# A change to a kernel

A Trainium2 kernel in Tile for eight cores. Each change is traced through the code before it is run; then its result is given, and at the end why.

## The inputs

From the reference program:

~~~python
D_MODEL = 1024
BATCH = 1
SEQ = 512
DEPTH = 2
N_HEADS = 16
HEAD_DIM = D_MODEL // N_HEADS
N_KV_HEADS = 4
GROUP = N_HEADS // N_KV_HEADS
ROT_DIM = HEAD_DIM // 4
ROPE_THETA = 500000.0
WINDOW = 128
BLOCK = 128
CONV_WIDTH = D_MODEL
CONV_K = 3
D_FF = -(-8 * D_MODEL // (3 * 256)) * 256
Q_W = N_HEADS * HEAD_DIM
KV_W = N_KV_HEADS * HEAD_DIM
IN_COLS = Q_W + 2 * KV_W + 3 * CONV_WIDTH + 2 * D_MODEL
RMS_EPS = 1e-6
NEG_INF = -1e30
kernel_name = "hybrid_gated_swa_shortconv_encoder"
_drawn_inputs = setup_float32
def setup_float32(seed: int = 0) -> dict:
    key = jax.random.key(0)
    ks = jax.random.split(key, 16)
    f32 = jnp.float32
    def nrm(k, shape, fan_in):
        return jax.random.normal(k, shape, f32) * (fan_in ** -0.5)
    def gain(k):
        return 1.0 + 0.05 * jax.random.normal(k, (DEPTH, D_MODEL), f32)
    return {
        "x": jax.random.normal(ks[0], (BATCH, SEQ, D_MODEL), f32),
        "g_pre_mix": gain(ks[1]),
        "w_in": nrm(ks[2], (DEPTH, D_MODEL, IN_COLS), D_MODEL),
        "attn_sink": 0.5 * jax.random.normal(ks[3], (DEPTH, N_HEADS), f32),
        "conv_w": nrm(ks[4], (DEPTH, CONV_K, CONV_WIDTH), CONV_K),
        "w_attn_proj": nrm(ks[5], (DEPTH, Q_W, D_MODEL), Q_W),
        "w_conv_proj": nrm(ks[6], (DEPTH, CONV_WIDTH, D_MODEL), CONV_WIDTH),
        "w_out": nrm(ks[7], (DEPTH, D_MODEL, D_MODEL), D_MODEL),
        "g_post_mix": gain(ks[8]),
        "g_pre_ffn": gain(ks[9]),
        "w_gate": nrm(ks[10], (DEPTH, D_MODEL, D_FF), D_MODEL),
        "w_up": nrm(ks[11], (DEPTH, D_MODEL, D_FF), D_MODEL),
        "w_down": nrm(ks[12], (DEPTH, D_FF, D_MODEL), D_FF),
        "g_post_ffn": gain(ks[13]),
    }
def setup_float32(seed=0):
    import zlib
    import numpy as np
    out = dict(_drawn_inputs(seed))
    spreads = {}
    factors = {'attn_sink': 8.0}
    for name, (base, spread) in spreads.items():
        noise = np.random.default_rng([zlib.crc32(name.encode()), seed]).standard_normal(out[name].shape)
        drawn = base * np.exp(spread * noise) if base else spread * noise
        out[name] = __import__('jax').numpy.asarray(drawn.astype(out[name].dtype))
    for name, factor in factors.items():
        out[name] = (out[name] * factor).astype(out[name].dtype)
    return out
def setup_inputs():
    return {k: jnp.asarray(v).astype(jnp.bfloat16) for k, v in setup_float32(0).items()}
~~~

## The kernel

This version passes the check below. Parts that the changes do not touch are left out, as marked.

~~~python
import re
import numpy as np
import ml_dtypes
from concourse import bass, mybir
_CORES = ("core_a", "core_b", "hbm")
AF = mybir.ActivationFunctionType
OP = mybir.AluOpType
BF = mybir.dt.bfloat16
F32 = mybir.dt.float32
I32 = mybir.dt.int32
G8 = [list(range(8))]
D = 1024
SEQ = 512
CH = 2
CW = SEQ // CH
NB = CW // 128
EPS = 1e-6
FK = 22
NF = 352
def input_shard_spec():
    c = _CORES
    return {
        "x": (None, None, c),
        "g_pre_mix": (None, c),
        "g_post_mix": (None, c),
        "g_pre_ffn": (None, c),
        "g_post_ffn": (None, c),
        "attn_sink": (None, c),
        "conv_w": (None, None, c),
        "w_attn_proj": (None, None, c),
        "w_conv_proj": (None, None, c),
        "w_out": (None, None, c),
        "w_gate": (None, None, c),
        "w_up": (None, None, c),
        "w_down": (None, None, c),
    }
def _consts():
    ident = np.eye(128, dtype=np.float32)
    i = np.arange(128)
    mask_prev = np.where(i[None, :] >= i[:, None], 0.0, -1e30)
    mask_next = np.where(i[None, :] <= i[:, None], 0.0, -1e30)
    swap = np.zeros((128, 128), np.float32)
    for h in range(2):
        for j in range(8):
            a, b = h * 64 + j, h * 64 + j + 8
            swap[a, b] = swap[b, a] = 1.0
    id2 = np.concatenate([np.eye(64), np.eye(64)], axis=1)
    sw2 = np.concatenate([swap[:64, :64], swap[:64, :64]], axis=1)
    dup = np.concatenate([np.concatenate([id2, sw2], axis=1), np.zeros((64, 256))], axis=0)
    return np.concatenate([ident, mask_prev, mask_next, swap, dup], axis=1).astype(ml_dtypes.bfloat16)
def _rope():
    pos = np.arange(SEQ, dtype=np.float32)
    ang = np.stack([pos * np.float32(500000.0 ** (-(2.0 * j) / 16.0)) for j in range(8)])
    cos = np.concatenate([np.cos(ang), np.cos(ang)])
    sin = np.concatenate([np.sin(ang), -np.sin(ang)])
    return np.concatenate([cos, sin], axis=1).astype(ml_dtypes.bfloat16)
NUDGE = {}
class Plan:
    LAT = {"PE": 0.2, "DVE": 0.13, "ACT": 0.15, "POOL": 0.13, "SP": 0.0}
    ENGINES = ("PE", "DVE", "ACT", "POOL", "SP")
    TICK = 3.4133
    PHASE = 1.73
    SHARED = "kv kv_0 q q_0 qkv rc rs kp kr vt vn xr xn1 xn3 xn4 xy xbc xR".split()
    bias = 8.0
    def __init__(self, slots):
        self.ops = []
        self.at = {}
        self.slots = slots
        self.filler = None
    def add(self, name, eng, dur, deps, emit, alloc=None, uses=(), dma=None, follows=()):
        assert name not in self.at, name
        self.at[name] = len(self.ops)
        m = re.match(r"(?:send[a-z]+)?([01i])([01])(.*)", name)
        lead = bool(m) and (m.group(2) == "0" or m.group(3) in self.SHARED)
        choice = dur if isinstance(dur, dict) else {eng: dur}
        self.ops.append(
            dict(
                name=name,
                choice=choice,
                two=isinstance(dur, dict),
                deps=list(deps),
                emit=emit,
                alloc=[] if alloc is None else (alloc if isinstance(alloc, list) else [alloc]),
                uses=list(uses),
                dma=dma,
                follows=list(follows),
                lead=lead,
            )
        )
    def prepare(self):
        ops = self.ops
        n = len(ops)
        self.pred = pred = [[self.at[d] for d in o["deps"]] for o in ops]
        self.maker = maker = {k: i for i, o in enumerate(ops) for _, k in o["alloc"]}
        self.users = {k: 0 for k in maker}
        for i, o in enumerate(ops):
            for k in o["uses"]:
                self.users[k] += 1
                if maker[k] not in pred[i]:
                    pred[i].append(maker[k])
        self.head = [[self.at[d] for d in o["follows"]] for o in ops]
        self.tail = [[] for _ in ops]
        self.succ = [[] for _ in ops]
        for i in range(n):
            for j in pred[i]:
                self.succ[j].append(i)
            for j in self.head[i]:
                self.tail[j].append(i)
        self.prio = prio = [0.0] * n
        left = [len(s) for s in self.succ]
        todo = [i for i in range(n) if not left[i]]
        while todo:
            i = todo.pop()
# ... lines 114 to 119 left out
            for j in pred[i]:
                left[j] -= 1
                if not left[j]:
                    todo.append(j)
    def order(self, nudge=()):
        ops, pred, succ, head, tail, maker = self.ops, self.pred, self.succ, self.head, self.tail, self.maker
        n = len(ops)
        prio = [p + self.bias * o["lead"] for p, o in zip(self.prio, ops)]
        for i, d in nudge:
            prio[i] += d
        missing = [len(p) + len(q) for p, q in zip(pred, head)]
        ready = {i: 0.0 for i in range(n) if not missing[i]}
        free = dict.fromkeys(self.ENGINES, 0.0)
        held = {c: [[0.0, None] for _ in range(k)] for c, k in self.slots.items()}
# ... lines 134 to 140 left out
        TICK, PHASE = self.TICK, self.PHASE
        def rate(k):
            if k not in streak:
                if cols.get(k - 1, 0.0) >= 3060:
                    streak[k] = rate_streak(k - 1) + 1
                else:
                    streak[k] = 0
            return (0.000833, 0.000417)[1] if streak[k] == 1 else (0.000833 if streak[k] == 0 else 0.000513)
        def rate_streak(k):
            rate(k)
            return streak[k]
        def matmul(t, c):
            while c > 0:
                k = int((t + PHASE) / TICK)
                r = rate(k)
                room = (k + 1) * TICK - PHASE - t
                m = min(c, room / r + 1e-6)
                cols[k] = cols.get(k, 0.0) + m
                t += m * r
                c -= m
            return t
        out = []
        for _ in range(n):
# ... lines 164 to 185 left out
            if e == "PE":
                gap = t - free["PE"]
                if self.filler and gap > 0.5:
# ... lines 189 to 192 left out
                    )
                    if f is not None:
                        g = free["PE"] + 0.05
                        while True:
# ... lines 197 to 206 left out
            x = fin + self.LAT[e]
            if o["dma"] is not None:
                s = max(fifo, t + {"POOL": 0.37, "SP": 1.2}[e])
                fifo = s + o["dma"]
# ... lines 211 to 222 left out
            for j in succ[i] + tail[i]:
                missing[j] -= 1
                if not missing[j]:
                    ready[j] = max([end[p] for p in pred[j]] + [begun[p] for p in head[j]])
            out.append((t, i, e))
# ... lines 228 to 234 left out
def kernel(tc, ins, outs):
    nc = tc.nc
    V, A, PE, SP = nc.vector, nc.scalar, nc.tensor, nc.sync
    ET = mybir.EngineType
# ... lines 239 to 242 left out
    T = {}
# ... lines 244 to 249 left out
    ):
        pid = SP.partition_id()
        def zt(key):
            t = T[key] = pz.tile([128, 2 * CW], F32, name="z")
            return t
        def st(key):
            t = T[key] = ps.tile([128, 512], F32, name="S")
            return t
        def mt(key):
            t = T[key] = pm.tile([128, CW], F32, name="sm")
            return t
        def wk(key, shape, dt, name, bufs=1):
            t = T[key] = work.tile(shape, dt, name=name, bufs=bufs)
            return t
        xin = keep.tile([128, 4, 128], BF, name="xin")
        cdram = nc.inline_tensor(_consts(), name="consts")
        cst = keep.tile([128, 768], BF, name="cst")
        rope = nc.inline_tensor(_rope(), name="rope")
        tab = keep.tile([128, 2, SEQ], BF, name="tab")
        ident = cst[:, 0:128]
        maskp = cst[:, 128:256]
        maskn = cst[:, 256:384]
        swap = cst[:, 384:512]
        id2 = cst[0:64, 512:640]
        sw2 = cst[0:64, 640:768]
        cos = tab[:, 0, :]
        sin = tab[:, 1, :]
        gv0 = keep.tile([2, 128], BF, name="gv0")
        gv = keep.tile([8, 128], BF, name="gv")
        gp1 = keep.tile([1, 4, 128], BF, name="gp1")
        sk1 = keep.tile([1, 4], BF, name="sk1")
        gt0 = keep.tile([128, 2], F32, name="gt0")
        gt = keep.tile([128, 8], F32, name="gt")
        gpost = keep.tile([128, 4, 128], F32, name="gpost")
        onesb = keep.tile([1, 128], BF, name="onesb")
        identf = keep.tile([128, 128], F32R, name="identf")
        sink = keep.tile([128, 4], F32, name="sink")
        nsink = keep.tile([128, 4], F32, name="nsink")
        xR = [keep.tile([128, NB, 128], F32R, name=f"xR{c}") for c in range(CH)]
        fill = keep.tile([128, 256], BF, name="fill")
        taps = keep.tile([128, 2, 3, 128], BF, name="taps")
        win = ins["w_in"]
        kvo = (pid // 2) * 64
        col = {
            "q": pid * 128,
            "k": kvo + 1024,
            "v": kvo + 1280,
            "cb": pid * 128 + 1536,
            "cc": pid * 128 + 2560,
            "cx": pid * 128 + 3584,
            "ga": pid * 128 + 4608,
            "gb": pid * 128 + 5632,
        }
        W = [dict(), dict()]
        for l in range(2):
            for n in ("q", "kv", "cc", "cx", "cb", "ga", "gb", "w_conv_proj", "w_attn_proj", "w_out"):
                W[l][n] = keep.tile([128, 8, 128], BF, name=f"w{l}{n}")
            for n in ("w_gate", "w_up"):
                W[l][n] = keep.tile([128, 8, NF], BF, name=f"w{l}{n}")
            W[l]["w_down"] = keep.tile([128, FK, 128], BF, name=f"w{l}down")
        def pieces(l, n, parts):
            def cut(dur, dst, src):
                step = 8 // parts
                return [
                    (dur / parts, dst[:, i * step : (i + 1) * step, :], src[:, i * step : (i + 1) * step, :])
                    for i in range(parts)
                ]
            if n in col:
                width = 64 if n in ("k", "v") else 128
                t = W[l]["kv"] if width == 64 else W[l][n]
                o = 64 if n == "v" else 0
                return cut(
# ... lines 322 to 341 left out
        def load(l, n, after, parts=1, depth=2):
            for i, (dur, dst, s) in enumerate(pieces(l, n, parts)):
                name = f"load{l}{n}{i}"
                def emit(dst=dst, s=s, prev=load.queue[-depth : 1 - depth]):
                    d = SP.dma_start(out=dst, in_=s)
                    for a in prev + after:
                        tc.add_manual_dep(
                            d.ins,
                            last[a].ins.name,
                            mybir.DependencyInfo(mybir.DependencyClass.Sync, mybir.DependencyReason.DATA),
                            reason="pace",
                        )
                    return d
# ... lines 355 to 357 left out
        load.queue = []
        last = {}
        def loaded(l, n):
            names = [o["name"] for o in plan.ops if o["name"].startswith(f"load{l}{n}") and o["name"][len(f"load{l}{n}"):].isdigit()]
            assert names, n
            return names
        bufs = {}
        for l in range(2):
            for c in range(CH):
                for n in ("x", "y", "o", "v", "m", "f"):
# ... lines 368 to 370 left out
                    else:
                        bufs[n, l, c] = bufs[n, 0, c] if l else keep.tile([128, k, CW], BF, name=f"r{n}{c}")
                for n in ("xs", "ms", "ys", "fs"):
                    bufs[n, l, c] = keep.tile([128, NB, 8, 2], F32, name=f"r{n}{l}{c}")
                    T[n, l, c] = keep.tile([128, NB, 2], F32, name=f"s{n}{l}{c}")
# ... lines 376 to 379 left out
        with tc.collective(replica_groups=G8, shared_outs=[b[:] for b in uniq], sems=n_sems) as cc:
            sems = list(cc.sems)
            def send_now(dst, src, pattern):
                s = sems.pop(0)
                inc = cc.remote_dma_broadcast_einops(
                    dst, src, remote_sem=s, repeat=pattern, sizes={"a": 16} if "a b" in pattern else None
                )
                return cc.wait_inc(s, inc, acquire=[dst])
            ROWS = "R (a b) c -> S (R a) b c"
            def send(name, deps, dst, src, pattern=ROWS, dur=1.456):
                add(name, "POOL", 0.37, deps, lambda: send_now(dst(), src(), pattern), dma=dur)
            def dve(name, dur, deps, f, **k):
                add(name, "DVE", dur, deps, f, **k)
            def act(name, dur, deps, f, **k):
                add(name, "ACT", dur, deps, f, **k)
            def pe(name, dur, deps, f, **k):
                add(name, "PE", dur, deps, f, **k)
            def rsqrt(k, recv):
                l, c, n = recv
                def red():
                    ms = wk(k + "ms", [128, NB], F32, "ms" + k[1:])
                    return V.tensor_reduce(
                        ms[:],
                        bufs[n, l, c][:].rearrange("p b r e -> p b (r e)"),
                        axis=mybir.AxisListType.X,
                        op=OP.add,
                    )
                dve(k + "r", 0.1, [f"send{n}{l}{c}"], red)
                def seed():
                    w = wk(k + "w", [128, NB], F32, "nw" + k[1:])
                    return V.tensor_scalar(
                        w[:].bitcast(I32),
                        T[k + "ms"][:].bitcast(I32),
                        -0.5,
                        float(0x5F3759DF),
                        op0=OP.mult,
                        op1=OP.add,
                    )
                def hh():
                    h = wk(k + "h", [128, NB], F32, "nh" + k[1:])
                    for b in range(NB):
                        w = T[k + "w"][:, b : b + 1]
                        r = V.scalar_tensor_tensor(
                            h[:, b : b + 1], w, T[k + "ms"][:, b : b + 1], w, op0=OP.mult, op1=OP.mult
                        )
                    return r
                def qq():
                    q = wk(k + "q", [128, NB], F32, "nq" + k[1:])
                    return V.scalar_tensor_tensor(
                        q[:], T[k + "h"][:], -10.0 / 3.0, T[k + "h"][:], op0=OP.add, op1=OP.mult
                    )
                def fin():
                    y = wk(k + "y", [128, NB], F32R, "ny" + k[1:])
                    return V.scalar_tensor_tensor(
                        y[:], T[k + "q"][:], 5.0, T[k + "w"][:], op0=OP.add, op1=OP.mult
                    )
# ... lines 436 to 441 left out
                def bc():
                    p = mt(k + "pb")
                    for b in range(NB):
                        i = PE.matmul(
                            p[:, b * 128 : (b + 1) * 128],
                            T[k + "y"][:, b : b + 1].broadcast_to([128, 128]),
                            identf[:],
                            start=True,
                            stop=True,
                        )
                    return i
# ... lines 453 to 468 left out
            def sums(k, src, scale, depss, n, l, c, uses=()):
                S = T[n, l, c]
# ... lines 471 to 500 left out
                def tr():
                    p = st(k + "xt")
                    for b in range(NB):
                        i = PE.matmul(p[:, b * 128 : (b + 1) * 128], src(b), idn, start=True, stop=True)
                    return i
# ... lines 506 to 565 left out
            def rows(t):
                return t[:, 0:CW].rearrange("p (b c) -> p b c", b=NB)
# ... lines 568 to 571 left out
                def pg():
                    t = wk(k + "pg", [128, NB, 128], F32, "pg" + k[1:])
                    return V.tensor_tensor(
                        t[:], rows(T[p]), gpost[:, gi, :].unsqueeze(1).broadcast_to([128, NB, 128]), op=OP.mult
                    )
                dve(k + "pg", 0.335, [f"gpost{gi // 2}", p, k + "s0", k + "s1"], pg, uses=[p])
                for b in range(NB):
                    def up(b=b):
                        if nxt is None and b == 0:
                            wk(k + "xo", [128, NB, 128], BF, "xo" + k[1:])
                        dst = xR[c] if nxt is not None else T[k + "xo"]
                        return V.scalar_tensor_tensor(
                            dst[:, b, :],
                            T[k + "pg"][:, b, :],
                            T[k + "y"][:, b : b + 1].bitcast(F32),
                            xR[c][:, b, :].bitcast(F32),
                            op0=OP.mult,
                            op1=OP.add,
                        )
# ... lines 591 to 601 left out
                        def store(b=b):
                            row = c * CW + b * 128
                            return SP.dma_start(
                                out=out[0, row : row + 128, :], in_=T["out", c][:, b, :, :].rearrange("p r c -> p (r c)")
                            )
# ... lines 607 to 612 left out
            def gain(n, l):
                return (gt0 if n == "pre_mix" else gt)[:, l : l + 1]
            def sp(name, dur, f, deps=()):
                add(name, "SP", 0.38, deps, f, dma=dur, follows=load.queue[-1:])
                load.queue.append(name)
            def ones():
                V.memset(fill[:], 0.0)
                return V.memset(onesb[:], 1.0)
            dve("fill0", 0.2, [], ones)
            def act0():
                A.activation(wk("act0", [1, 128], BF, "act0")[:], onesb[:], AF.Tanh)
                return A.dma_start(out=gv0[:], in_=ins["g_pre_mix"][:, :])
# ... lines 625 to 627 left out
            dve("init", 0.14, ["id"], lambda: V.tensor_copy(identf[:], ident))
            def sums0():
                for l in range(2):
                    for c in range(CH):
                        for n in ("xs", "ms", "ys", "fs"):
                            r = V.memset(T[n, l, c][:, :, 1:2], EPS / 8 * 64.0 / 9.0)
                return r
            dve("sums0", 0.2, [], sums0)
            def g_pe0():
                p = mt("pg0")
                return PE.matmul(p[:, 0:2], gv0[:], ident[0:2, 0:2], start=True, stop=True)
            pe("g_pe0", 2, ["act0", "id"], g_pe0, alloc=("pm", "pg0"))
            dve("gt0", 0.1, [], lambda: V.tensor_copy(gt0[:], T["pg0"][:, 0:2]), uses=["pg0"])
            def g_pe():
                p = mt("pg")
                return PE.matmul(p[:, 0:8], gv[:], ident[0:8, 0:8], start=True, stop=True)
            pe("g_pe", 8, ["gvl0", "gvl1", "id"], g_pe, alloc=("pm", "pg"))
            dve("gt", 0.1, [], lambda: V.tensor_copy(gt[:], T["pg"][:, 0:8]), uses=["pg"])
            def mk_taps():
                for l in range(2):
                    for i in range(3):
                        r = V.tensor_scalar(taps[:, l, i, :], ident, gt[:, 2 + 3 * l + i : 3 + 3 * l + i], None, op0=OP.mult)
                return r
            dve("taps", 1.0, ["gt"], mk_taps)
            for h in range(2):
                def gp_pe(h=h):
                    p = st(f"pg{h + 1}")
                    return PE.matmul(
                        p[:, 0:256],
                        onesb[:],
                        gp1[:, 2 * h : 2 * h + 2, :].rearrange("o l c -> o (l c)"),
                        start=True,
                        stop=True,
                    )
# ... lines 662 to 674 left out
                )
            def sk_pe():
                p = mt("psk")
                return PE.matmul(p[:, 0:4], onesb[:], sk1[:], start=True, stop=True)
            pe("sk_pe", 4, ["skl", "fill0"], sk_pe, alloc=("pm", "psk"))
            def sk():
                V.tensor_copy(sink[:], T["psk"][:, 0:4])
                return V.tensor_scalar(nsink[:], T["psk"][:, 0:4], -1.0, None, op0=OP.mult)
            dve("sink", 0.2, [], sk, uses=["psk"])
            def tab0():
                V.memset(tab[:, 0, :], 1.0)
                return V.memset(tab[:, 1, :], 0.0)
# ... lines 687 to 698 left out
            def held(f):
                def g():
                    d = f()
                    for a in ("i0xg", "i1xg"):
                        tc.add_manual_dep(
                            d.ins,
                            last[a].ins.name,
                            mybir.DependencyInfo(mybir.DependencyClass.Sync, mybir.DependencyReason.DATA),
                            reason="pace",
                        )
                    return d
                return g
# ... lines 711 to 751 left out
            def window(g):
                return max(0, g - 1), min(3, g + 1) + 1
            def layer(l):
                kr, vn, uu = f"{l}kr", f"{l}vn", f"{l}u"
                def shared():
                    wk(kr, [128, SEQ], BF, "kr")
                    wk(vn, [128, 4, 64], BF, "Vn")
                    u = wk(uu, [128, SEQ + 2], BF, "u")
                    V.memset(u[:, 0:1], 0.0)
                    return V.memset(u[:, SEQ + 1 : SEQ + 2], 0.0)
                dve(f"sh{l}", 0.14, ["01osb", "00cw", "01cw"] if l else [], shared)
                for c in range(CH):
                    first_half(l, c, kr, vn, uu)
                for c in range(CH):
                    second_half(l, c)
            def first_half(l, c, kr, vn, uu):
# ... lines 768 to 792 left out
                def R():
                    return T[k + "xR"]
                def qkv():
                    return V.tensor_tensor(
                        wk(k + "qkv", [128, 2, CW], BF, "qkv" + k[1:])[:],
                        T[k + "b0"][:].rearrange("p (h c) -> p h c", h=2),
                        R()[:].unsqueeze(1).broadcast_to([128, 2, CW]),
                        op=OP.mult,
                    )
# ... lines 802 to 814 left out
                def rot(n, half, m, a, b, dst):
                    def f():
                        p = st(k + n + "p")
                        PE.matmul(p[:, 0:CW], a, T[k + "rc"][0:m, half, :], start=True, stop=False)
                        return PE.matmul(p[:, 0:CW], b, T[k + "rs"][0:m, half, :], start=False, stop=True)
                    pe(k + n + "p", 512, [k + "rc", k + "rs"] + (["cst"] if l == 0 else []), f, alloc=("ps", k + n + "p"))
                    def g(e):
                        if e == "ACT":
                            return A.activation(dst(), T[k + n + "p"][:, 0:CW], AF.Copy)
                        return V.tensor_copy(dst(), T[k + n + "p"][:, 0:CW])
                    add(k + n + "r", None, {"ACT": 0.264, "DVE": 0.331}, [f"sh{l}"], g, uses=[k + n + "p"])
                rot("k", 0, 64, id2, sw2, lambda: T[kr][:, cs])
                rot("q", 1, 128, ident, swap, lambda: wk(k + "qr", [128, CW], BF, "qr" + k[1:])[:])
                def vt():
                    p = st(k + "vt")
                    for b in range(NB):
                        r = PE.matmul(
                            p[:, b * 64 : (b + 1) * 64],
                            T[k + "qkv"][64:128, 0, b * 128 : (b + 1) * 128],
                            ident[64:128, 64:128],
                            start=True,
                            stop=True,
                        )
                    return r
                pe(k + "vt", 128, [k + "qkv"], vt, alloc=("ps", k + "vt"))
                def vnb(e):
                    dst = T[vn][:, c * NB : (c + 1) * NB, :].rearrange("p b d -> p (b d)")
                    if e == "ACT":
                        return A.activation(dst, T[k + "vt"][:, 0:128], AF.Copy)
                    return V.tensor_copy(dst, T[k + "vt"][:, 0:128])
                add(k + "vn", None, {"ACT": 0.2, "DVE": 0.2}, [f"sh{l}"], vnb, uses=[k + "vt"])
                def ev(n, src, dep, other, dst):
                    dve(
                        k + n,
                        0.335,
                        [k + src] + dep,
                        lambda: V.tensor_tensor(dst(), T[k + src], other(), op=OP.mult),
                        uses=[banks[src]],
                    )
# ... lines 854 to 874 left out
                o = c * CW
                def cw():
                    p = st(k + "cw")
                    for i in range(3):
                        r = PE.matmul(
                            p[:, 0:CW], taps[:, l, i, :], T[uu][:, o + i : o + i + CW], start=(i == 0), stop=(i == 2)
                        )
                    return r
                pe(k + "cw", 768, ["taps", f"{l}0uu", f"{l}1uu"], cw, alloc=("ps", k + "cw"))
                dve(
# ... lines 885 to 887 left out
                    lambda: V.tensor_tensor(T[k + "cbr"][:], T[k + "cw"][:, 0:CW], T[k + "cbr"][:], op=OP.mult),
                    uses=[k + "cw"],
                )
                send(f"sendv{l}{c}", [k + "cv"], lambda: bufs["v", l, c][:], lambda: T[k + "cbr"][:])
                def gg():
                    t = wk(k + "gg", [128, 2, CW], BF, "gg" + k[1:])
                    return V.tensor_tensor(
                        t[:],
                        T[k + "b3"][:].rearrange("p (g c) -> p g c", g=2),
                        R()[:].unsqueeze(1).broadcast_to([128, 2, CW]),
                        op=OP.mult,
                    )
                dve(k + "gg", 0.6, [k + "ga", k + "gb", k + "xR"], gg, uses=[k + "b3"])
                act(
                    k + "tg",
                    0.52,
                    [k + "gg"],
                    lambda: A.activation(T[k + "gg"][:], T[k + "gg"][:], AF.Tanh, scale=0.5),
                )
                for b in range(NB):
# ... lines 908 to 913 left out
                    def cols(b=b):
                        if b == 0:
                            pass
                        wk(f"{k}a{b}mx", [128, 2], F32, f"mx{b}" + k[1:])
                        wk(f"{k}a{b}nm", [128, 2], F32, f"nm{b}" + k[1:])
                        wk(f"{k}a{b}den", [128, 2], F32, f"den{b}" + k[1:])
                        wk(f"{k}a{b}es", [128, 2], F32, f"es{b}" + k[1:])
                        wk(f"{k}a{b}rec", [128, 2], F32, f"rec{b}" + k[1:])
                    def sc(bs=bs, k0=k0, k1=k1, nk=nk, g=g, kb_=kb_):
                        p = [st(f"{kb_}{h}S") for h in range(2)]
                        for h in range(2):
                            hs = slice(h * 64, (h + 1) * 64)
                            r = PE.matmul(
                                p[h][:, 0 : nk * 128],
                                T[k + "qr"][hs, bs],
                                T[kr][hs, k0 * 128 : k1 * 128],
                                start=True,
                                stop=False,
# ... lines 932 to 945 left out
                    pe(
                        kb_ + "S",
                        128 * (nk + 2 * (nk - 1)) + 200,
                        [k + "qr"] + [x + "kr" for x in need],
                        sc,
                        alloc=[("ps", f"{kb_}{h}S") for h in range(2)],
                    )
                    for h in range(2):
                        i = f"{kb_}{h}"
                        def mx(i=i, h=h, nk=nk, cols=cols, kb_=kb_):
                            if h == 0:
                                cols()
                            return V.tensor_reduce(
                                T[kb_ + "mx"][:, h : h + 1],
                                T[i + "S"][:, 0 : nk * 128],
                                axis=mybir.AxisListType.X,
                                op=OP.max,
                            )
                        dve(i + "mx", 0.07 + 0.131 * nk, [f"{kb_}0mx"] if h else [], mx, uses=[i + "S"])
                        def ex(i=i, h=h, nk=nk, kb_=kb_):
                            P = wk(i + "P", [128, 384], BF, "P" + i[1:])
                            return A.activation(
                                P[:, 0 : nk * 128],
                                T[i + "S"][:, 0 : nk * 128],
                                AF.Exp,
                                scale=0.125,
                                bias=T[kb_ + "nm"][:, h : h + 1],
                                accum_out=T[kb_ + "den"][:, h : h + 1],
                            )
                        act(i + "P", 0.2 + 0.12 * nk, [kb_ + "nm"], ex, uses=[i + "S"])
                    dve(
                        kb_ + "nm",
                        0.08,
                        [f"{kb_}0mx", f"{kb_}1mx", "sink"],
                        lambda kb_=kb_: V.scalar_tensor_tensor(
                            T[kb_ + "nm"][:],
# ... lines 982 to 988 left out
                    dve(
# ... lines 990 to 992 left out
                        lambda kb_=kb_: V.tensor_tensor(
                            T[kb_ + "es"][:], T[kb_ + "nm"][:], sink[:, 2 * l : 2 * l + 2], op=OP.add
                        ),
                    )
# ... lines 997 to 1016 left out
                    for h in range(2):
                        i = f"{kb_}{h}"
                        def diag(e, i=i, h=h, kb_=kb_):
                            t = wk(i + "dg", [128, 128], BF, "dg" + i[1:])
                            r = T[kb_ + "rec"][:, h : h + 1]
                            if e == "ACT":
                                return A.activation(t[:], ident, AF.Copy, scale=r)
                            return V.tensor_scalar(t[:], ident, r, None, op0=OP.mult)
                        add(i + "dg", None, {"DVE": 0.163, "ACT": 0.2}, [kb_ + "rec"], diag)
                        def ptr(i=i, nk=nk):
                            p = st(i + "pt")
                            for j in range(nk):
                                js = slice(j * 128, (j + 1) * 128)
                                r = PE.matmul(p[:, js], T[i + "P"][:, js], T[i + "dg"][:], start=True, stop=True)
                            return r
                        pe(i + "pt", 128 * nk, [i + "dg", i + "P"], ptr, alloc=("ps", i + "pt"))
                        def ptc(e, i=i, nk=nk):
                            P = wk(i + "PT", [128, 384], BF, "PT" + i[1:])
                            if e == "ACT":
                                return A.activation(P[:, 0 : nk * 128], T[i + "pt"][:, 0 : nk * 128], AF.Copy)
                            return V.tensor_copy(P[:, 0 : nk * 128], T[i + "pt"][:, 0 : nk * 128])
                        add(i + "PT", None, {"ACT": 0.06 + 0.105 * nk, "DVE": 0.07 + 0.131 * nk}, [], ptc, uses=[i + "pt"])
                        def pv(i=i, h=h, bs=bs, k0=k0, nk=nk, first=(b == 0 and h == 0)):
                            if first:
                                st(k + "oT")
                            for j in range(nk):
                                r = PE.matmul(
                                    T[k + "oT"][h * 64 : (h + 1) * 64, bs],
                                    T[vn][:, k0 + j, :],
                                    T[i + "PT"][:, j * 128 : (j + 1) * 128],
                                    start=(j == 0),
                                    stop=(j == nk - 1),
                                )
                            return r
                        d = [i + "PT"] + [x + "vn" for x in need]
                        if b == 0 and h == 0:
                            pe(i + "pv", 128 * nk, d, pv, alloc=("ps", k + "oT"))
                        else:
                            pe(i + "pv", 128 * nk, d + [f"{k}a00pv"], pv, uses=[k + "oT"])
                act(
                    k + "osb",
                    0.264,
                    [f"{k}a{b}{h}pv" for b in range(NB) for h in range(2)],
                    lambda: A.activation(wk(k + "osb", [128, CW], BF, "osb" + k[1:])[:], T[k + "oT"][:, 0:CW], AF.Copy),
                    uses=[k + "oT"],
                )
                send(f"sendo{l}{c}", [k + "osb"], lambda: bufs["o", l, c][:], lambda: T[k + "osb"][:])
            def second_half(l, c):
                k = f"{l}{c}"
                for n, w, m, g in (("zc", "w_conv_proj", "m2", 1), ("za", "w_attn_proj", "m1", 0)):
                    src = bufs["v" if n == "zc" else "o", l, c]
                    mm(
                        k + n,
# ... lines 1070 to 1072 left out
                        lambda kk, src=src: src[:, kk, :],
                        [f"send{'v' if n == 'zc' else 'o'}{l}{c}"] + loaded(l, w),
                    )
                    dve(
                        k + m,
                        0.335,
                        [k + n, k + "tg"],
                        lambda n=n, m=m, g=g: V.scalar_tensor_tensor(
                            wk(k + m, [128, CW], BF, m + k[1:])[:],
                            T[k + "gg"][:, g, :],
                            1.0,
                            T[k + n],
# ... lines 1085 to 1089 left out
                dve(
                    k + "mi",
                    0.2,
                    [k + "m1", k + "m2"],
                    lambda: V.tensor_tensor(
                        T[k + "m1"][:], T[k + "m1"][:], T[k + "m2"][:], op=OP.add
                    ),
                )
                send(f"sendm{l}{c}", [k + "mi"], lambda: bufs["m", l, c][:], lambda: T[k + "m1"][:])
                rowmm(k + "mp", [8], W[l]["w_out"], bufs["m", l, c], [[f"sendm{l}{c}"] + loaded(l, "w_out")])
                xdep = [f"xR{c}"] if l == 0 else []
                post(k + "m", l, c, l, "ms", ("y", l, gain("pre_ffn", l)), xdep)
                pre_scale(k + "y", (l, c, "ys"), False)
                yb = bufs["y", l, c]
                for j in range(3):
# ... lines 1105 to 1107 left out
                    for half, (n, w) in enumerate((("g", "w_gate"), ("u", "w_up"))):
# ... lines 1109 to 1117 left out
                        dve(
                            kj + n + "r",
                            0.335,
                            [kj + "g", kj + "u", k + "yR"],
                            lambda n=n, kj=kj, m=m: V.tensor_tensor(
                                wk(kj + n + "r", [128, CW], BF, f"f{n}r" + kj[1:])[0:m, :],
                                T[kj + n][0:m, :],
                                T[k + "yR"][0:m, :],
                                op=OP.mult,
                            ),
# ... lines 1128 to 1140 left out
                        [kj + "gr", kj + "ur"],
                        lambda kj=kj, m=m: V.tensor_tensor(
                            T[kj + "ur"][0:m, :],
                            T[kj + "gr"][0:m, :],
                            T[kj + "ur"][0:m, :],
                            op=OP.mult,
                        ),
                    )
                    dve(
                        kj + "f",
                        0.335,
                        [kj + "a", kj + "t"],
                        lambda kj=kj, m=m: V.scalar_tensor_tensor(
                            T[kj + "ur"][0:m, :],
                            T[kj + "t"][0:m, :],
                            1.0,
                            T[kj + "ur"][0:m, :],
                            op0=OP.add,
                            op1=OP.mult,
                        ),
                    )
                    send(
                        f"sendf{l}{c}{j}",
                        [kj + "f"],
                        lambda j=j, nb=nb: bufs["f", l, c][:, 8 * j : 8 * j + nb, :],
                        lambda kj=kj, m=m: T[kj + "ur"][0:m, :],
                        dur=1.456 if j < 2 else 1.092,
                    )
                rowmm(
                    k + "fp",
                    [8, 8, 6],
                    W[l]["w_down"],
                    bufs["f", l, c],
                    [[f"sendf{l}{c}{j}"] + loaded(l, "w_down") for j in range(3)],
                )
                post(k + "f", l, c, 2 + l, "fs", ("x", 1, gain("pre_mix", 1)) if l == 0 else None, [])
            for n in ("k", "v", "q", "cc", "cx", "cb", "ga", "gb"):
                load(1, n, [], 2 if n in ("k", "v") else 4, 3)
            for n in ("w_conv_proj", "w_attn_proj", "w_out"):
                load(1, n, [], 2, 3)
            for n, depth in (("w_gate", 3), ("w_up", 3), ("w_down", 8)):
                load(1, n, [], 4, depth)
            layer(0)
            layer(1)
            def filler():
                p = pz.tile([128, 2 * CW], F32, name="z")
                return PE.matmul(p[:, 0:CW], fill[:, 0:128], fill[:], start=True, stop=True)
            plan.filler = dict(name="fill", emit=filler, two=False)
            with tc.manual_schedule(engines={ET.PE, ET.Activation, ET.DVE, ET.Pool, ET.SP}):
                plan.prepare()
                for o, e in plan.order([(plan.at[k], d) for k, d in NUDGE.items()]):
                    last[o["name"]] = o["emit"](e) if o["two"] else o["emit"]()
~~~

## The check

Each version is built for the chip and then run in the instruction-level simulator with its race detector on. The run must end, and the outputs must be finite and agree with the reference within bounds. A version can fail by a data race, a semaphore race, a deadlock, NaN or inf, wrong values, a read of memory that it has not written, or a refusal by the build. The simulator fills memory that was never written with NaN and refuses most reads of bytes that still belong to an earlier tile. Tile gives a tile its slot at its first write; tiles of one tag take their slots in the order in which the code first writes them, while other ready work may be reordered; a deadlock over slots is found when the kernel is built. The race detector takes semaphore waits and drains, with what follows from them, as order. Queue order serves between TensorE's matmuls and transposes, except in the row-tile case below; on another engine it does not order a compute instruction's write after an earlier compute instruction's read, whatever the distance. It also counts as data races, when nothing orders them, two engines on one PSUM bank and 32-partition quadrant, reads included; two matmuls from different row tiles of one tiling mode into one bank and quadrant; and two Pool instructions in which different Q7 cores both read or both write the same 16 partitions, the cores being counted from each operand's start partition. A wait on an engine's compute instruction covers its earlier compute instructions. Most reads of SBUF or PSUM bytes last written under another tensor's name are refused, padding included.

## Change 1, to the kernel above

~~~diff
--- before.py
+++ after.py
@@ -54,14 +54,129 @@
     cos = np.concatenate([np.cos(ang), np.cos(ang)])
     sin = np.concatenate([np.sin(ang), -np.sin(ang)])
     return np.concatenate([cos, sin], axis=1).astype(ml_dtypes.bfloat16)
-NUDGE = {}
+NUDGE = {
+    "fill0": -10, "act0": 3.25, "xin": -7.5, "id": 16.25, "init": 3, "sums0": 0.75, "g_pe0": 58, "gt0": -5.5,
+    "g_pe": 5.25, "gt": 2.5, "taps": -2.75, "gp_pe0": 34.75, "gpost0": -1, "gp_pe1": 6.25, "gpost1": 65.5,
+    "sk_pe": -20, "sink": 11, "tab0": 8.25, "load0k0": -20, "load0v0": 9.25, "tab1": -8.25, "tab2": 6.25,
+    "load0q0": -0.25, "cst": 32, "skl": -22.5, "gvl0": 25.75, "gvl1": -1.5, "i0tr": 21.75, "i0xg": -5,
+    "sendx00": -11.25, "i0s0": -31.5, "i0s1": -31, "sendxs00": 3.5, "xR0": -10.5, "i1tr": -18.5, "i1xg":
+    -11.25, "sendx01": -10.5, "i1s0": 3, "i1s1": 13.75, "sendxs01": -20, "xR1": -47.5, "load0cc0": 9,
+    "load0cx0": 11.75, "load0cb0": 7.75, "load0gb0": -4.25, "gpl0": 16.25, "gpl1": 5.25, "load0w_conv_proj0":
+    -9.5, "load0w_attn_proj0": -20.25, "load0w_out0": 0.5, "load0w_out1": 2.25, "load0w_gate0": 1.5,
+    "load0w_gate1": -3.5, "load0w_gate3": -1.25, "load0w_up0": -15.75, "load0w_up1": -8, "load0w_up2": 0.75,
+    "load0w_up3": -10.25, "load0w_down0": -29.75, "load0w_down1": 2.25, "load0w_down2": -10.75,
+    "load0w_down3": 2.25, "load0w_down4": -13.5, "load0w_down5": -3.5, "load0w_down6": -4, "load0w_down7":
+    0.25, "load0w_down8": 1.5, "load0w_down9": -21.25, "load0w_down10": -18.25, "load0w_down11": -23.75,
+    "load0w_down12": -26.5, "load0w_down13": 22.75, "load0w_down14": -3.5, "load0w_down15": 6.5, "load1k0":
+    -7.75, "load1k1": -18, "load1v0": 3.5, "load1v1": -4.25, "load1q0": -5.5, "load1q1": 7, "load1q3": -13.75,
+    "load1cc0": 5.25, "load1cc1": 9, "load1cc2": -5.5, "load1cc3": 28.5, "load1cx0": -58.25, "load1cx1": -1.5,
+    "load1cx2": 3, "load1cx3": 2, "load1cb0": -3.25, "load1cb1": 1.25, "load1cb2": 4, "load1cb3": 6.75,
+    "load1ga0": 4.5, "load1ga1": -1.75, "load1ga2": 7.25, "load1ga3": -38, "load1gb0": 6.25, "load1gb1": -8.5,
+    "load1gb2": -5.25, "load1gb3": 6.25, "load1w_conv_proj0": -21.5, "load1w_conv_proj1": 5.25,
+    "load1w_attn_proj0": 7, "load1w_attn_proj1": 8.75, "load1w_out0": 14.25, "load1w_out1": 50.5,
+    "load1w_gate0": 17.75, "load1w_gate1": -0.25, "load1w_gate2": 14.5, "load1w_gate3": 9.75, "load1w_up0": 5,
+    "load1w_up1": 36.75, "load1w_up2": -1.25, "load1w_up3": 9, "load1w_down0": 9, "load1w_down1": 9,
+    "load1w_down2": 9, "load1w_down3": -16.75, "load1w_down4": 15, "load1w_down5": 2, "load1w_down6": 16,
+    "load1w_down7": 21.25, "load1w_down8": -11.5, "load1w_down9": 10.5, "load1w_down10": 9, "load1w_down11":
+    9.25, "load1w_down12": 9, "load1w_down13": 9, "load1w_down14": 4.25, "load1w_down15": 6.5, "sh0": -3.25,
+    "00xr": 3, "00xn1": -4.5, "00xn3": -6, "00xn4": -13.75, "00xy": -23.75, "00xbc": -0.25, "00xR": -10,
+    "00xR2": -11.25, "00kv_0": 0.5, "00kv": 5, "00q_0": 3.75, "00q": 5.25, "00cc_0": -12, "00cc": -2,
+    "00cx_0": -12.75, "00cx": 6.5, "00cb": -15, "00ga_0": 11.25, "00ga": -13, "00gb_0": -59.25, "00gb": 26.25,
+    "00qkv": -7, "00rc": -23.5, "00rs": -22.75, "00kp": 11.5, "00qp": -32.5, "00qr": -6.25, "00vt": 6, "00vn":
+    1, "00ccr": -6, "00uu": 43.75, "00cbr": -22.75, "00cw": -14, "sendv00": 5.5, "00gg": -9.25, "00tg": 15.5,
+    "00a0S": 23, "00a00mx": -0.25, "00a00P": -25.5, "00a01P": 13.75, "00a0nm": -8.25, "00a0es": 11.5,
+    "00a0den": 4, "00a0rec": 9, "00a00dg": -9.5, "00a00pt": 7.75, "00a00PT": -0.75, "00a00pv": -2.25,
+    "00a01dg": -24.25, "00a01pt": 17, "00a01PT": -17.75, "00a01pv": -2, "00a1S": 6.25, "00a10mx": 17.25,
+    "00a10P": 4.25, "00a11P": 15, "00a1sm": 9.75, "00a1es": -7.5, "00a1den": 4.5, "00a1rec": -5.75, "00a10dg":
+    14.75, "00a10pt": 11.5, "00a10PT": -7.25, "00a10pv": -14.5, "00a11dg": -9.5, "00a11pt": 24.75, "00a11PT":
+    -51.5, "00a11pv": 29, "00osb": 3.25, "sendo00": -2.75, "01xn1": 13.25, "01xn4": 9.75, "01xy": -3.25,
+    "01xbc": 4, "01xR": -4.25, "01xR2": 15.5, "01kv_0": 2.25, "01kv": 32.5, "01q_0": -72, "01q": -6.25,
+    "01cc_0": -95.25, "01cc": -9.75, "01cx_0": 8.5, "01cx": -4.25, "01cb_0": -10.5, "01cb": -20.25, "01ga_0":
+    -129.25, "01ga": -6.25, "01gb_0": 54.25, "01qkv": -0.75, "01rc": -7.5, "01rs": 4, "01kr": -6.5, "01qp":
+    -22, "01qr": -10, "01vt": 4.25, "01vn": 11.25, "01ccr": -7.25, "01uu": -3.75, "01cbr": -2.5, "01cw":
+    -26.25, "01cv": -21.25, "sendv01": -1.5, "01tg": -51.75, "01a0S": 12.5, "01a00mx": 2, "01a00P": 1.5,
+    "01a01mx": -17.5, "01a01P": 1, "01a0nm": 3.75, "01a0sm": 47.5, "01a0es": 2, "01a0den": -2.25, "01a0rec":
+    10.5, "01a00pt": 2.5, "01a00PT": -4.25, "01a00pv": 19, "01a01dg": 7.25, "01a01pt": 0.5, "01a01PT": -1,
+    "01a01pv": 4.75, "01a1S": -37.25, "01a10mx": -19.25, "01a10P": 30, "01a11mx": 6.25, "01a11P": 1, "01a1nm":
+    1, "01a1es": -1, "01a1den": -17.5, "01a1rec": 22, "01a10dg": 36.5, "01a10pt": 2.75, "01a10PT": 5.5,
+    "01a10pv": -6.5, "01a11dg": -4.25, "01a11pt": 13.25, "01a11PT": -6, "01a11pv": 7.75, "01osb": -8.25,
+    "sendo01": -17.5, "00zc_0": 13.5, "00zc": -1.75, "00m2": -6.25, "00za_0": 41.75, "00za": 21.25, "sendm00":
+    -51, "00mp": -3.5, "00ms0": -8.25, "sendms00": -1.5, "00mr": 0.5, "00mn1": -5, "00mn3": 19.25, "00mn4":
+    -19.75, "00my": -11.25, "00mpg": -27.5, "00mx1": 7, "00mntr": 3.25, "00mnxg": -1, "sendy00": 2.25,
+    "00mns0": -1.5, "00mns1": 3, "sendys00": -14.25, "00yr": 31.25, "00yn1": 7.75, "00yn3": 16.75, "00yn4":
+    46.5, "00yy": -0.5, "00ybc": 39.25, "00yR": 7.75, "00j0g_0": 4.75, "00j0g": -58.25, "00j0gr": 2.5,
+    "00j0u_0": -35.5, "00j0u": -17.25, "00j0t": -1.25, "00j0a": 6.25, "00j0f": 20.5, "sendf000": -19.25,
+    "00j1g_0": -74.25, "00j1g": -13, "00j1gr": 0.75, "00j1u_0": 7, "00j1u": 30.25, "00j1ur": -24, "00j1t":
+    -35.25, "00j1a": 12, "00j1f": 9.25, "sendf001": -34.75, "00j2g_0": 23, "00j2g": -1.25, "00j2gr": 1,
+    "00j2u_0": -29.5, "00j2u": 2.5, "00j2ur": -16.75, "00j2t": -44.25, "00j2a": -4, "00j2f": 5.75, "sendf002":
+    -1, "00fp_0": 14.5, "00fp_1": -3.25, "00fp": 9.5, "00fs0": -7, "00fs1": 8.25, "sendfs00": -20.5, "00fr":
+    0.25, "00fn1": 7, "00fn3": 0.25, "00fn4": -6.25, "00fy": 22.75, "00fpg": 8.75, "00fx0": 19, "00fx1": 2.75,
+    "00fntr": 6.75, "sendx10": 26.5, "00fns0": 4.5, "00fns1": 8.25, "sendxs10": 24, "01zc_0": 8, "01zc":
+    -25.5, "01m2": -3.75, "01za_0": -14.75, "01za": -16, "01m1": 8.25, "01mi": -11, "sendm01": -2.25, "01mp":
+    -3.5, "01ms0": -14.75, "01ms1": 4.25, "sendms01": -4, "01mr": 13.25, "01mn3": 23, "01mn4": 8.25, "01my":
+    1.25, "01mpg": 3.75, "01mx0": 4, "01mx1": -4.75, "01mntr": 4.5, "01mnxg": -8.75, "sendy01": 4.25,
+    "01mns0": -24.5, "01mns1": -2.75, "sendys01": -1.75, "01yr": 13, "01yn1": 8.25, "01yn3": 3.5, "01yy": -4,
+    "01ybc": 19, "01yR": 27.5, "01j0g_0": -8.75, "01j0g": -30.75, "01j0gr": 2, "01j0u_0": -8, "01j0u": 0.75,
+    "01j0ur": 15.75, "01j0t": -41, "01j0a": -6.25, "01j0f": 0.75, "sendf010": -9, "01j1g_0": 14, "01j1g":
+    -11.25, "01j1gr": 17.75, "01j1u_0": -1.75, "01j1u": -7.75, "01j1ur": -23, "01j1t": 4.5, "01j1a": -8.5,
+    "01j1f": 2.25, "sendf011": -8.75, "01j2g_0": -12, "01j2g": -25.5, "01j2u_0": -10.5, "01j2u": 15.25,
+    "01j2ur": -2.5, "01j2t": -1.25, "01j2a": -8.75, "01j2f": -0.75, "sendf012": -4.25, "01fp_0": 13.25,
+    "01fp_1": 9.25, "01fp": -0.25, "01fs0": 3, "01fs1": -3.5, "sendfs01": -13, "01fr": 2.75, "01fn1": -6,
+    "01fn3": -0.5, "01fn4": 2, "01fy": 21.75, "01fpg": -25, "01fx0": -50.25, "01fx1": 4.75, "01fntr": -9.25,
+    "01fnxg": 14.25, "sendx11": -9.25, "01fns1": 7.25, "sendxs11": -31.5, "sh1": -5.25, "10xr": 13.5, "10xn1":
+    -23.25, "10xn3": -3.25, "10xn4": 0.5, "10xy": -35, "10xbc": -7.5, "10xR": -12.75, "10xR2": -4.25,
+    "10kv_0": 30.5, "10kv": 30, "10q_0": 10.75, "10q": 2, "10cc_0": -10, "10cc": -24, "10cx_0": 3.5, "10cx":
+    -3.75, "10cb_0": -9.25, "10cb": 10, "10ga_0": 0.25, "10ga": 11.5, "10gb_0": -49, "10gb": -27.25, "10qkv":
+    4.25, "10rc": 22.5, "10rs": -25.25, "10kp": -31.75, "10qp": 40.25, "10qr": -5.5, "10vt": 0.5, "10vn":
+    -7.75, "10uu": 43.5, "10cbr": 4.75, "10cv": -4, "sendv10": 9, "10gg": 5, "10a0S": -19.5, "10a00mx": -7.5,
+    "10a00P": 26.25, "10a01mx": 12, "10a01P": 0.5, "10a0nm": -5.25, "10a0sm": 4, "10a0es": -50.75, "10a0den":
+    -0.25, "10a0rec": -2.5, "10a00dg": -14.25, "10a00pt": -0.25, "10a00PT": 0.25, "10a00pv": 10.75, "10a01dg":
+    5.5, "10a01pt": -5.75, "10a01PT": -1.5, "10a01pv": 3.5, "10a10mx": -30.75, "10a10P": -34.25, "10a11mx":
+    22.25, "10a11P": 2, "10a1nm": -4, "10a1sm": 27.75, "10a1es": 1.25, "10a10dg": 6, "10a10pt": -30,
+    "10a10PT": -15.5, "10a10pv": -4, "10a11dg": 6.5, "10a11pt": 1.25, "10a11PT": -9.25, "10a11pv": 4.5,
+    "10osb": -24.75, "sendo10": 5, "11xr": 26, "11xn1": 23, "11xn3": -2, "11xn4": 10.75, "11xy": 3.25, "11xR":
+    61.5, "11xR2": 27.75, "11kv_0": 8.5, "11kv": 58.25, "11q_0": 78.5, "11q": 11, "11cc_0": -44, "11cc": -55,
+    "11cx_0": 20.25, "11cx": -1.25, "11cb_0": -72.25, "11cb": 15.5, "11ga_0": -36.75, "11ga": -4.25, "11gb_0":
+    -24.75, "11gb": 2, "11rc": 16, "11rs": 5, "11kp": 9.75, "11kr": 9.25, "11qp": -93, "11qr": 9, "11vt":
+    34.75, "11vn": 5.75, "11ccr": 15.5, "11uu": 11.75, "11cbr": 3.5, "11cw": -11.5, "11cv": -1.5, "sendv11":
+    -24.75, "11gg": 6, "11tg": -2, "11a0S": 7.75, "11a00mx": 9.25, "11a00P": -4.75, "11a01mx": -2.25,
+    "11a01P": 1.75, "11a0nm": 0.25, "11a0sm": 10.25, "11a0es": 40.25, "11a0den": -3.75, "11a0rec": -17,
+    "11a00dg": 18.25, "11a00pt": 0.25, "11a00PT": 31.75, "11a00pv": -25.75, "11a01dg": 19.5, "11a01pt": 14.75,
+    "11a01PT": 5.25, "11a01pv": 2.25, "11a1S": 2.5, "11a10mx": 5, "11a10P": 19.5, "11a11mx": 0.75, "11a11P":
+    0.25, "11a1nm": -0.25, "11a1sm": 16, "11a1den": 3.5, "11a1rec": 27.25, "11a10dg": -4.75, "11a10pt": 8.5,
+    "11a10PT": -0.25, "11a10pv": 10.25, "11a11dg": -5.25, "11a11pt": 11.75, "11a11PT": -2.25, "11a11pv":
+    14.75, "11osb": -8, "sendo11": -13.5, "10zc_0": 6.75, "10zc": 6.5, "10m2": -18.75, "10za_0": -18.75,
+    "10za": -13.75, "10m1": 24.5, "10mi": 43, "sendm10": 6, "10mp": 12.75, "10ms0": 3.25, "10ms1": 2.25,
+    "sendms10": -7.5, "10mr": 5.5, "10mn1": -6.25, "10mn3": 2.25, "10mn4": -10, "10my": 38.75, "10mpg": 2.25,
+    "10mx0": -4.5, "10mx1": 2.5, "10mntr": -0.25, "10mnxg": -12.25, "sendy10": -12.75, "10mns0": -6.75,
+    "10mns1": -19.25, "sendys10": -2, "10yr": -8.75, "10yn1": -4.25, "10yn3": -14.5, "10yn4": -2.75, "10yy":
+    4.25, "10ybc": 16.5, "10j0g_0": -3, "10j0g": -19, "10j0gr": 6, "10j0u_0": -39.25, "10j0u": 7, "10j0ur":
+    -13.5, "10j0t": 4.25, "10j0a": 5, "10j0f": 0.25, "sendf100": -5, "10j1g_0": -25.25, "10j1g": 14.5,
+    "10j1gr": -16.75, "10j1u_0": -2.25, "10j1u": -6, "10j1ur": -4, "10j1t": -7.5, "10j1a": -1.75, "10j1f":
+    -8.5, "sendf101": -16.25, "10j2g_0": -0.25, "10j2g": 2.75, "10j2gr": 6.5, "10j2u_0": 3.75, "10j2u": -30,
+    "10j2ur": -2, "10j2t": -1.5, "10j2a": 8, "10j2f": -25, "sendf102": -9.75, "10fp_0": -2.5, "10fp_1": 23.5,
+    "10fp": -5, "10fs0": -1, "10fs1": 14.5, "sendfs10": 0.25, "10fr": -8.75, "10fn1": -1.75, "10fn3": 0.75,
+    "10fn4": -5.25, "10fy": -17.25, "10fpg": 5, "10fx0": 26.75, "10fx1": 8.75, "sendout100": -15.75,
+    "store00": 23, "sendout101": 30.75, "store01": -21.5, "11zc_0": 28.5, "11zc": 19.5, "11m2": -16.75,
+    "11za_0": -12, "11za": 10.75, "11m1": 39, "11mi": 7.25, "sendm11": -21.5, "11mp": 14.5, "11ms0": 5.5,
+    "11ms1": 23, "sendms11": -39.25, "11mr": 5.75, "11mn1": -17.75, "11mn3": -18.75, "11mn4": 2.75, "11mpg":
+    0.75, "11mx0": 4.25, "11mx1": 16.25, "11mntr": 2.75, "11mnxg": 3, "sendy11": -1.25, "11mns0": -5.75,
+    "11mns1": -7.5, "sendys11": 12.75, "11yr": -3.75, "11yn3": 4, "11yn4": -2.5, "11ybc": 5, "11yR": -3.75,
+    "11j0g_0": 26, "11j0g": 22, "11j0gr": 34.75, "11j0u_0": -16.5, "11j0u": -1.5, "11j0ur": -4.25, "11j0t":
+    2.25, "11j0a": 33.75, "11j0f": -0.75, "sendf110": -34.75, "11j1g_0": 13.75, "11j1g": 18, "11j1gr": -6.5,
+    "11j1u_0": 28.25, "11j1u": 28, "11j1ur": 28.75, "11j1t": 17.5, "11j1a": 2.25, "11j1f": 17, "sendf111":
+    -14.75, "11j2g_0": -110.75, "11j2g": 20.75, "11j2gr": -2, "11j2u_0": 9, "11j2u": -8.25, "11j2ur": -21.5,
+    "11j2t": 1, "11j2a": 7.75, "11j2f": -0.25, "sendf112": -15.25, "11fp_0": 11, "11fp_1": 33.5, "11fs0": 6.5,
+    "11fs1": -0.75, "sendfs11": 4.75, "11fr": 15.75, "11fn3": 31, "11fn4": -20.5, "11fy": -8.25, "11fx0": 6,
+    "11fx1": 9.5, "sendout110": -12.25, "store10": 4, "sendout111": -15.75, "store11": -4,
+}
 class Plan:
     LAT = {"PE": 0.2, "DVE": 0.13, "ACT": 0.15, "POOL": 0.13, "SP": 0.0}
     ENGINES = ("PE", "DVE", "ACT", "POOL", "SP")
     TICK = 3.4133
     PHASE = 1.73
     SHARED = "kv kv_0 q q_0 qkv rc rs kp kr vt vn xr xn1 xn3 xn4 xy xbc xR".split()
-    bias = 8.0
+    bias = 4.0
     def __init__(self, slots):
         self.ops = []
         self.at = {}
~~~

### Trace

1. Hunks, in order.
 - `NUDGE = {}` becomes a table from operation names to numbers, from `"fill0": -10` to `"store11": -4`. It touches no tile, shape or index directly.
 - `bias = 8.0` becomes `bias = 4.0`. It touches the priority of operations flagged `lead`.
 - No emitter, slot count, tag, semaphore count or `deps` list is edited. What can change is the order of emission, the engine of two-engine operations, and where fillers fall.

2. How the table is consumed. The call is `plan.order([(plan.at[k], d) for k, d in NUDGE.items()])`, and inside it `prio[i] += d`. Does a key exist for every entry? Checked against printed names: `"fill0"`, `"sums0"`, `"taps"`, `"sink"`, `"sh0"`, `"00a0S"`, `"00a00pv"`, `"sendf000"` and `"01mpg"` all come from printed `add` forms. For layer 1, `load(1, n, [], 2 if n in ("k", "v") else 4, 3)` gives `load1k0`, `load1k1` and `load1q0` to `load1q3`; `w_out` with two parts gives `load1w_out0` and `load1w_out1`. For `w_down` the parts argument is 4 while the table goes to `load1w_down15`. `pieces` is partly left out, so its splitting of `w_down` cannot be read. The layer 0 load calls are also left out. Nothing printed contradicts a key.

3. What a priority can do. `missing = [len(p) + len(q) for p, q in zip(pred, head)]`, `ready` starts with operations at zero missing, and after each emission the code does `missing[j] -= 1` for `succ[i] + tail[i]`. An operation therefore enters `ready` only after all its `deps`, its slot makers and its `follows` have been emitted. A nudge of -129.25 on `01ga_0` cannot lift anything over an edge. The question becomes which needed orders lack an edge.

4. Writers before readers. `00a0`: `mx` with h=0 calls `cols()`, which makes `mx`, `nm`, `den`, `es` and `rec`. `mx` with h=1 carries `[f"{kb_}0mx"]`. `nm` carries both `mx` and `"sink"`. `ex` carries `kb_ + "nm"`. `ptr` carries `i + "dg"` and `i + "P"`; `pv` carries `PT` and `x + "vn"` for each needed chunk. Score matmuls carry `x + "kr"`. The convolution carries `f"{l}0uu"` and `f"{l}1uu"`, so columns of both chunks exist before `T[uu][:, o + i : o + i + CW]` is read. Each of these reads has an edge; the `es` to `rec` dependency lists are partly left out.

5. `pv` into `oT`. With b=0 and h=0 it allocates. The later ones carry `f"{k}a00pv"`, so `T[k + "oT"]` exists. One `pv` operation runs `start=(j == 0)` to `stop=(j == nk - 1)` in one emission, so no other group opens in the middle of it, whatever the nudges on `00a10pv` (-14.5) or `00a11pv` (29) do. `osb` carries all four.

6. Groups split over several operations. Names such as `00kv_0`, `00kv`, `00q_0` and `00q` show a sum emitted in two pieces, and `qkv` reads `T[k + "b0"]` as two halves of one [128, 512] float32 tile, which is 2048 bytes, one bank. Could the new table put `q_0` between `kv_0` and `kv`? The Trainium skill's page on PSUM says a `first_mm` matmul clears the bits of the whole bank in the quadrants written, so the other group's next matmul would overwrite its partial sum. Whether an edge or the start flags prevent this is in the left-out body of `mm`. The same applies to `ga`/`gb` (`01gb_0` at 54.25) and the `g`/`u` pairs. No printed line shows an interleaving that fails; this remains the principal open risk.

7. Tags reused by layer. `wk(..., bufs=1)` with names ending in `k[1:]` shares one slot between layers 0 and 1 for the same chunk. Could layer 1's tile be written before layer 0's last reader is emitted? Take `gg` of chunk 0: read by `00m1` and `00m2`. `10gg` needs `10ga` and so the layer 1 `x` send, behind `00f`, behind `sendm00`, which carries `00mi`, which carries `00m1` and `00m2`. The printed chain orders the reads first. The `x` block itself is in `post`, partly left out.

8. Work tiles shared by both chunks: `kr`, `Vn` and `u`. `sh1` carries `["01osb", "00cw", "01cw"]`, which covers readers of `u` fully. `00osb` is missing from that list. Could a layer 1 write to `kr` or `Vn` come before a layer 0 read by chunk 0? `sh1` writes only `u`; `kr` and `Vn` are first written by `10kr`/`11kr` and `10vn`/`11vn`. For chunk 0, `10kr` follows `00za`, which needs `sendo00` and so `00osb` and all its `pv` reads. For `11kr` the chain passes no attention operation of chunk 0: `sendo01`, `01za`, down to the layer 1 `x` of chunk 1. A schedule in which chunk 1 finishes layer 0 wholly before `00a1` runs is not excluded by an edge.

9. Does the table reach that schedule? Chunk 0 operations feed first; `01a*S` needs `00kr` only where the window reaches back. For inversion, `00a11pv` or an earlier chunk 0 attention operation would have to sit ready while the layer 0 feed-forward block of chunk 1 runs, with several remote sends and stretches waiting on them. `order` fills engines from `ready`, and `00a11pv` has +29, `00a1S` +6.25, `00a11P` +15. The negative ones, `00a11PT` at -51.5 and `00qp` at -32.5, lower an operation against other ready work but not for a whole layer half. The chunk 1 counterparts are pushed down as well (`01q_0` -72, `01cc_0` -95.25). The inversion is not forecast.

10. Remote buffers. `bufs[n, l, c] = bufs[n, 0, c] if l` makes some receive tiles serve both layers. Could another core's layer 1 send land before a layer 0 read here? For `v` and `o` of chunk 0, a peer's `sendv10` needs its layer 1 `x`, which needs every core's `sendf00*`, and this core sends those after `y`, after `m`, after `00zc` and `00za` have been read. The order travels by data, not by priority. `send_now` takes `sems.pop(0)` in emission order, and all eight cores emit the same list, so each send has the same semaphore on each core. The number of sends is unchanged.

11. Pace edges. `emit` in `load` reads `last[a].ins.name` for `prev + after`. `prev` comes from earlier queue entries, and `sp` shows `follows=load.queue[-1:]` chaining the queue; the `add` inside `load` is left out. Nudges on loads, such as `load1cx0` -58.25, move a chained entry only after its predecessor. `held` reads `last["i0xg"]` and `last["i1xg"]`, whose dependency list is left out.

12. Constant setup. `act0` reads `onesb`, `g_pe0` carries `act0` and `id`, `taps` carries `gt`, and `gt` uses `pg`. `fill0` drops by 10, but `sk_pe` carries `"fill0"`. The filler matmul reads `fill`, zeroed by `fill0`, and a filler needs a gap on PE. The first PE work depends on transfers, while `fill0` has no dependency and is ready at time 0.0. `sums0` likewise is ready at 0.0 with +0.75 and DVE has little else early; its edge to the sends lies in `sums`, partly left out.

13. Slots and deadlock. `order` tracks `held = {c: [[0.0, None] ...]}` for PSUM classes, and an operation takes a slot in that simulation before emission. Emission follows that order under `manual_schedule`, so first writes of a tag follow the simulated allocation. SBUF totals do not change. A stall over PSUM slots would need the left-out selection lines to fail.

14. Weighing. The change only reshuffles a list that is kept topological by `missing`. The riskiest new access is the second matmul group opening in a shared bank (`q_0` beside `kv`), whose guard is not printed; if unguarded, finite wrong values would come first. The next is `Vn`/`kr` reuse, closed in practice by the greedy order. For the printed reads, the line that closes the question is `missing[j] -= 1` with its test. The forecast is that the version passes.

Verdict before the run: it passes the check (chance of passing: 85 in 100).

### Result

The version read memory that it had not written, or went out of bounds.

~~~text
concourse.bass_interp.WorkerFailure: Worker process crashed during simulation: 1 (exit code 1), 3 (exit code 1), 4 (exit code 1), 5 (exit code 1), 7 (exit code 1), 8 (exit code 1)
Worker 1 raised RuntimeError: Attempt to read data for sbuf tensor fill_127 (id: 22) accessed memory that's uninitialized
(The other workers' errors are in this exception's `raised`, and on stderr.)
~~~

## Trying a fix

The message says that several workers read uninitialized memory in `fill_127`, the SBUF tile `fill`. Its only printed reader is `filler`, which multiplies `fill[:, 0:128]` by `fill[:]`. Its only writer is `ones`, the emitter of `fill0`. Fillers are not planned operations and have no `deps`: a PE gap above 0.5 starts them at `free["PE"] + 0.05`, so the first gap gives 0.05. `fill0` is ready at 0.0, but `"fill0": -10` lets other ready DVE work such as `sums0`, 0.2 long, go first. A filler is then likely emitted before the memset, and so waits for nothing. Step 12 took readiness at 0.0 as enough. The memset must precede every filler whatever the priorities. Emitting it ahead of the loop supplies that and keeps the whole table; `onesb` moves with it.

~~~diff
--- before.py
+++ after.py
@@ -734,5 +734,5 @@
                 V.memset(fill[:], 0.0)
                 return V.memset(onesb[:], 1.0)
-            dve("fill0", 0.2, [], ones)
+            dve("fill0", 0.2, [], lambda: filled)
             def act0():
                 A.activation(wk("act0", [1, 128], BF, "act0")[:], onesb[:], AF.Tanh)
@@ -1304,4 +1304,5 @@
             with tc.manual_schedule(engines={ET.PE, ET.Activation, ET.DVE, ET.Pool, ET.SP}):
                 plan.prepare()
+                filled = ones()
                 for o, e in plan.order([(plan.at[k], d) for k, d in NUDGE.items()]):
                     last[o["name"]] = o["emit"](e) if o["two"] else o["emit"]()
~~~

Both memsets are now emitted before any planned operation or filler, so every read of `fill` and `onesb` has an earlier writer to wait on. `fill0` keeps its place in the plan and returns the same instruction, so edges and counts stay. No space is added. The remaining risks are a second fault of the reshuffled order: groups split in a shared bank, the `sums0` columns, or the slot that fillers share with `z`. None of these has a printed line that fails. Chance of passing: 82 in 100.

The patched version passed the check.

The run confirms that the version passes once `ones()` is emitted ahead of the loop; the patched version was not run on a chip. The patch cures the fault. It gives up the effect of `"fill0": -10` on the two memsets, while the plan still counts 0.2 for `fill0`. That a filler came first through a gap at 0.05 was a guess at left-out lines, and whether `"fill0": -10`, another entry or the new `bias` put it first was not tested apart. The message lists six crashed workers but prints the error of worker 1 alone, so it does not show that several read `fill_127`. Moving `onesb` along was not tested alone.

## Why change 1 failed

Tile derives a wait from accesses already traced, so a read traced before its only write has nothing to wait for. The filler's dict, `plan.filler = dict(name="fill", emit=filler, two=False)`, carries no dependency. Before the change likely only the planned order, with `fill0` emitted ahead of any filler, protected the read; no printed edge did.

On a chip the filler would multiply leftover bytes into a `z` tile that this function hands to no reader, and the memset has no producer to miss. As printed, outputs would likely be unharmed; not run.

The trace in hindsight. Step 12 went wrong. It reached the right pair and closed it with "`fill0` has no dependency and is ready at time 0.0". Ready is not emitted. It also said "The first PE work depends on transfers", which is the very condition that opens a gap and invites a filler.

Step 3 asked the right question, which needed orders lack an edge, but step 14 rested on a list "kept topological by `missing`" and took `missing[j] -= 1` to close it for the printed reads. The filler's read of `fill` is printed, and the filler is outside that list: its dict has only `name`, `emit` and `two`, while `add` stores `deps`. Putting that dict beside `if self.filler and gap > 0.5` and `"fill0": -10` would have shown a read that no edge keeps behind its writer.

Step 12 also lists `act0` as reading `onesb` without naming an edge to `fill0`; its `deps` are left out. The patched version writes `onesb` ahead of the loop too, so that read no longer rests on one.

To carry over. When a change moves scheduling priorities, look for instructions emitted outside the dependency list, such as a gap filler, and check that something other than priority puts the writer of each operand before them.
